# A change to a kernel

A Trainium2 kernel in Tile. Each change is traced through the code before it is run; then its result is given, and at the end why.

## The inputs

From the reference program:

~~~python
D_MODEL = 1024
BATCH = 1
SEQ = 1024
DEPTH = 1
MLA_HEADS = 8
MLA_Q_RANK = 384
MLA_KV_RANK = 256
MLA_NOPE = 64
MLA_ROPE = 32
MLA_V = 64
MLA_SCALE = 1.0 / math.sqrt(MLA_NOPE + MLA_ROPE)
ROPE_THETA = 10000.0
FOX_HEADS = 8
FOX_DIM = 64
FOX_SCALE = 1.0 / math.sqrt(FOX_DIM)
D_FF = 2816
CONV_WIDTH = 3
BLOCK_Q = 128
EPS = 1e-6
N_ADA = 6
IN_SPLITS = (
    MLA_Q_RANK,
    MLA_KV_RANK,
    MLA_ROPE,
    FOX_HEADS * FOX_DIM,
    FOX_HEADS * FOX_DIM,
    FOX_HEADS * FOX_DIM,
    FOX_HEADS,
    D_MODEL,
    D_MODEL,
)
D_IN = sum(IN_SPLITS)
IN_OFFSETS = tuple(int(v) for v in np.cumsum(IN_SPLITS)[:-1])
kernel_name = "hybrid_mla_fox_convffn_adaln"
_drawn_inputs = setup_inputs
def setup_inputs(seed: int = 0) -> dict:
    key = jax.random.key(seed)
    ks = jax.random.split(key, 24)
    nrm = lambda k, shape, fan: jax.random.normal(k, shape, jnp.float32) * (fan ** -0.5)
    L = DEPTH
    x = jax.random.normal(ks[0], (BATCH, SEQ, D_MODEL), jnp.float32)
    c = jax.random.normal(ks[1], (BATCH, D_MODEL), jnp.float32)
    offsets = jax.random.randint(ks[2], (BATCH, 1), 0, 4096, dtype=jnp.int32)
    positions = offsets + jnp.arange(SEQ, dtype=jnp.int32)[None, :]
    return {
        "x": x,
        "c": c,
        "positions": positions,
        "w_ada": 0.5 * nrm(ks[3], (L, D_MODEL, N_ADA * D_MODEL), D_MODEL),
        "b_ada": 0.01 * jax.random.normal(ks[4], (L, N_ADA * D_MODEL), jnp.float32),
        "norm_mix_g": 1.0 + 0.1 * jax.random.normal(ks[5], (L, D_MODEL), jnp.float32),
        "w_in": nrm(ks[6], (L, D_MODEL, D_IN), D_MODEL),
        "q_norm_g": 1.0 + 0.1 * jax.random.normal(ks[7], (L, MLA_Q_RANK), jnp.float32),
        "w_uq": nrm(ks[8], (L, MLA_Q_RANK, MLA_HEADS * (MLA_NOPE + MLA_ROPE)), MLA_Q_RANK),
        "kv_norm_g": 1.0 + 0.1 * jax.random.normal(ks[9], (L, MLA_KV_RANK), jnp.float32),
        "w_ukv": nrm(ks[10], (L, MLA_KV_RANK, MLA_HEADS * (MLA_NOPE + MLA_V)), MLA_KV_RANK),
        "b_forget": jax.random.uniform(ks[11], (L, FOX_HEADS), jnp.float32, 1.0, 6.0),
        "w_o_mla": nrm(ks[12], (L, MLA_HEADS * MLA_V, D_MODEL), MLA_HEADS * MLA_V),
        "w_o_fox": nrm(ks[13], (L, FOX_HEADS * FOX_DIM, D_MODEL), FOX_HEADS * FOX_DIM),
        "w_out": nrm(ks[14], (L, D_MODEL, D_MODEL), D_MODEL),
        "norm_ffn_g": 1.0 + 0.1 * jax.random.normal(ks[15], (L, D_MODEL), jnp.float32),
        "w_up": nrm(ks[16], (L, D_MODEL, 2 * D_FF), D_MODEL),
        "conv_w": nrm(ks[17], (L, CONV_WIDTH, 2 * D_FF), CONV_WIDTH),
        "conv_b": 0.01 * jax.random.normal(ks[18], (L, 2 * D_FF), jnp.float32),
        "w_down": nrm(ks[19], (L, D_FF, D_MODEL), D_FF),
        "norm_final_g": 1.0 + 0.1 * jax.random.normal(ks[20], (D_MODEL,), jnp.float32),
    }
def setup_inputs(seed=0):
    import zlib
    import numpy as np
    out = dict(_drawn_inputs(seed))
    spreads = {}
    factors = {'b_ada': 6.231,
     'norm_mix_g': 5.39,
     'q_norm_g': 8.0,
     'w_uq': 3.321,
     'kv_norm_g': 8.0,
     'conv_b': 42.141,
     'norm_ffn_g': 4.031}
    for name, (base, spread) in spreads.items():
        noise = np.random.default_rng([zlib.crc32(name.encode()), seed]).standard_normal(out[name].shape)
        drawn = base * np.exp(spread * noise) if base else spread * noise
        out[name] = __import__('jax').numpy.asarray(drawn.astype(out[name].dtype))
    for name, factor in factors.items():
        out[name] = (out[name] * factor).astype(out[name].dtype)
    return out
~~~

## The kernel

This version passes the check below. Parts that the changes do not touch are left out, as marked.

~~~python
import math
import numpy as np
import concourse.bass as bass
from concourse import mybir
from concourse.masks import make_identity
F32 = mybir.dt.float32
R32 = mybir.dt.float32r
BF16 = mybir.dt.bfloat16
I32 = mybir.dt.int32
AF = mybir.ActivationFunctionType
ALU = mybir.AluOpType
AX = mybir.AxisListType
PSUM = bass.MemoryType.PSUM
DRAM = bass.MemoryType.DRAM
P = 128
S = 1024
D = 1024
NT = S // P
KD = D // P
DFF = 2816
NJ = DFF // P
# ... lines 22 to 27 stand in the diff
def short_parts(value, bits, n):
    parts, rest = [], value
    for _ in range(n - 1):
        e = math.floor(math.log2(abs(rest)))
        q = 2.0 ** (e - bits + 1)
        part = math.floor(rest / q) * q
        parts.append(part)
        rest -= part
    parts.append(float(np.float32(rest)))
    return parts
class Pool:
    def __init__(self, tc, name, side=None, space=None):
        kw = {} if space is None else {"space": space}
        if side is not None:
            kw["side"] = side
        self.cm = tc.tile_pool(name=name, bufs=1, reuse_waits="tile", **kw)
        self.pool = self.cm.__enter__()
        self.name = name
        self.n = 0
    def __call__(self, shape, dt, tag, bufs=1):
        self.n += 1
        return self.pool.tile(list(shape), dt, tag=tag, name=f"{self.name}_{tag}_{self.n}", bufs=bufs)
    def close(self):
        self.cm.__exit__(None, None, None)
class Block:
    def __init__(self, tc, a):
        self.tc, self.nc, self.a = tc, tc.nc, a
    def dma(self, out, in_):
        out, in_ = (x.bitcast(F32) if x.dtype == R32 else x for x in (out, in_))
        self.nc.sync.dma_start(out, in_)
    def hi_act(self, out, in_, scale=1.0):
        self.nc.scalar.activation(out, in_, AF.Copy, scale=scale)
# ... lines 60 to 63 left out
    def lo_dve(self, out, in_, hi):
        self.nc.vector.tensor_tensor(out=out, in0=in_, in1=f32(hi), op=ALU.subtract)
    def lo_pool(self, out, in_, hi):
        self.nc.gpsimd.tensor_tensor(out=out, in0=in_, in1=f32(hi), op=ALU.subtract)
    def lo_scaled(self, out, in_, scale, hi):
        self.nc.vector.scalar_tensor_tensor(out=out, in0=in_, scalar=scale, in1=f32(hi), op0=ALU.mult, op1=ALU.subtract)
    def mm3(self, ps, lh, ll, rh, rl, start, stop, onto=False):
        mm = self.nc.tensor.matmul
        mm(ps, lhsT=lh, rhs=rh, start=start, stop=False, skip_group_check=onto)
        mm(ps, lhsT=lh, rhs=rl, start=False, stop=False, skip_group_check=onto)
        mm(ps, lhsT=ll, rhs=rh, start=False, stop=stop, skip_group_check=onto)
    def rstd(self, pool, ss, n, tag="rstd"):
        nc = self.nc
        v = pool([P, 4], F32, tag, 4)
        nc.vector.tensor_scalar(out=v[:, 0:1], in0=ss, scalar1=1.0 / n, scalar2=EPS, op0=ALU.mult, op1=ALU.add)
# ... lines 79 to 82 left out
        nc.vector.scalar_tensor_tensor(out=v[:, 3:4], in0=v[:, 2:3], scalar=1.5, in1=v[:, 1:2], op0=ALU.add, op1=ALU.mult)
        return v[:, 3:4]
    def build(self):
        tc = self.tc
        self.const = Pool(tc, "const", "left")
        self.small = Pool(tc, "small", "left")
        self.wr = Pool(tc, "wr", "left")
        self.dram = Pool(tc, "dram", space=DRAM)
        self.pairs = [(0, p) for p in range(4)] + [(1, p) for p in range(4)]
        self.ops, self.vals = {}, {}
        self.constants()
        self.scratch()
        self.ps = Pool(tc, "ps0", space=PSUM)
        self.modulated_input()
        self.project_dense()
        self.ps.close()
        self.attention()
        for name, phase in (("ps2", self.mix_and_up), ("ps3", self.ffn_down)):
# ... lines 101 to 107 stand in the diff
        self.ident = c([P, P], F32, "ident")
        make_identity(nc, self.ident)
        self.identb = c([P, P], BF16, "identb")
        nc.vector.tensor_copy(self.identb, self.ident)
        mask = self.wr([P, 1024], F32, "wr", 2)[:, :P]
        nc.gpsimd.memset(mask, 0.0)
        nc.gpsimd.affine_select(out=mask, in_=mask, pattern=[[-1, P]], compare_op=ALU.is_ge, fill=-1e30, base=0, channel_multiplier=1)
        self.maskb = c([P, P], BF16, "maskb")
        nc.vector.tensor_copy(self.maskb, mask)
        ones = self.wr([P, 1024], F32, "wr", 2)[:, :P]
        nc.vector.memset(ones, 1.0)
        self.ones_r = c([P, P], R32, "ones")
        nc.vector.tensor_copy(self.ones_r, ones)
        self.ones = f32(self.ones_r)
    def scratch(self):
        d = self.dram
        self.d_rope = d([2, P, S], F32, "rope")
        self.d_krope = d([32, 2, S], F32, "krope")
        self.d_qx = d([8, 4, S], F32, "qx")
        self.d_kx = d([8, 4, S], F32, "kx")
        self.d_mq = [d([P, 2, S], F32, f"mq{p}") for p in range(4)]
        self.d_mr = [d([P, 2, S], F32, f"mr{p}") for p in range(2)]
        self.d_mk = [d([P, 2, S], F32, f"mk{p}") for p in range(4)]
        self.d_v = [d([P, NT, 8, P], F32, f"v{b}") for b in range(2)]
        self.d_gate = [d([P, S], F32, f"gate{k}") for k in range(16)]
        self.d_o = [d([P, S], F32, f"o{k}") for k in range(8)]
        self.d_acc = [d([P, D], F32, f"acc{k}") for k in range(6)]
        self.d_row = d([1, D], F32, "row")
        self.d_x1 = [d([P, D], F32, f"x1{k}") for k in range(NT)]
        self.d_act = [d([P, S], F32, f"act{j}") for j in range(NJ)]
    def columns(self, st):
        nc, a, ps, small = self.nc, self.a, self.ps, self.small
        crow = st([KD, P], F32, "crow")
# ... lines 141 to 145 left out
        pt, pp = ps([P, 512], F32, "tr", 2), ps([P, 512], F32, "trl", 2)
        nc.tensor.transpose(pt[:, 0:KD], crow, self.ident[:KD, :KD])
        nc.tensor.transpose(pp[:, 0:NT], prow, self.ident[:NT, :NT])
        sig = st([P, KD], F32, "sig")
        nc.scalar.activation(sig, self.ones[:, 0:KD], AF.Sigmoid)
        nc.scalar.activation(sig, pt[:, 0:KD], AF.Sigmoid)
        self.cact = small([P, KD], F32, "cact")
        nc.vector.tensor_tensor(out=self.cact, in0=pt[:, 0:KD], in1=sig, op=ALU.mult)
# ... lines 154 to 156 left out
    def rope_tables(self, st, pos):
        nc, ps = self.nc, self.ps
# ... lines 159 to 169 left out
        for big, parts in ((two_pi * 65536.0, short_parts(two_pi * 65536.0, 11, 4)), (two_pi, short_parts(two_pi, 8, 5))):
            nc.vector.tensor_scalar(out=n, in0=ang, scalar1=1.0 / big, scalar2=magic, op0=ALU.mult, op1=ALU.add)
# ... lines 172 to 185 left out
        for which, src in ((0, self.cos), (1, self.sin)):
# ... lines 187 to 192 left out
            for h in range(2):
                pt = ps([P, 512], F32, "tr", 2)
                for t in range(4):
                    nc.tensor.transpose(pt[:, t * P : (t + 1) * P], wide[:, 4 * h + t].rearrange("p a b c -> p (a b c)"), self.ident)
                nc.scalar.activation(tab[:, h * 512 : (h + 1) * 512], pt, AF.Copy)
            self.dma(self.d_rope[which], tab)
    def ada_group(self, g, pool, dst, load, wide, gain=None, bufs=2):
        nc, a, ps = self.nc, self.a, self.ps
        bb = pool([1, D], F32, "brow", bufs)
        self.dma(bb, a["b_ada"][0:1, g * D : (g + 1) * D])
        halves = [slice(0, 512), slice(512, 1024)]
        one = self.ones[0:1, :]
        if gain is not None:
            gg = pool([1, D], F32, "grow", 1)
            self.dma(gg, gain)
            for sl in halves:
                p = ps([P, 512], F32, "mm", 4)
                nc.tensor.matmul(p, lhsT=one, rhs=gg[:, sl], start=True, stop=True)
                nc.scalar.activation(dst[:, sl], p, AF.Copy)
        sums = [ps([P, 512], F32, "mm", 4) for _ in halves]
        for p, sl in zip(sums, halves):
            nc.tensor.matmul(p, lhsT=one, rhs=bb[:, sl], start=True, stop=False)
        acc = pool([P, D], F32, "acc", bufs)
        for k in range(KD):
            w = load()
            self.dma(w, a["w_ada"][0, k * P : (k + 1) * P, g * D : (g + 1) * D])
            if k == 0:
                nc.vector.tensor_scalar(out=acc, in0=w, scalar1=self.cact[:, 0:1], scalar2=None, op0=ALU.mult)
            elif k % 2 == 0:
                nc.vector.scalar_tensor_tensor(out=acc, in0=w, scalar=self.cact[:, k : k + 1], in1=acc, op0=ALU.mult, op1=ALU.add)
            else:
                for p, sl in zip(sums, halves):
                    nc.tensor.matmul(p, lhsT=wide[:, k // 2, :], rhs=w[:, sl], start=False, stop=False)
        for sl in halves:
            p = sums.pop(0)
            nc.tensor.matmul(p, lhsT=self.ones, rhs=acc[:, sl], start=False, stop=True)
            if gain is not None:
                nc.vector.scalar_tensor_tensor(out=dst[:, sl], in0=p, scalar=1.0, in1=dst[:, sl], op0=ALU.add, op1=ALU.mult)
            else:
                nc.scalar.activation(dst[:, sl], p, AF.Copy)
    def late_rows(self, pool):
        nc, a = self.nc, self.a
        for g in (2, 4, 3, 5):
            for h in range(2):
                sl = slice(h * 512, (h + 1) * 512)
                acc = pool([P, 512], F32, "acc")
                for k in range(KD):
                    w = pool([P, 512], F32, "lw", 2)
                    self.dma(w, a["w_ada"][0, k * P : (k + 1) * P, g * D + h * 512 : g * D + (h + 1) * 512])
                    nc.gpsimd.tensor_scalar(out=acc if k == 0 else w, in0=w, scalar1=self.cact[:, k : k + 1], scalar2=1.0, op0=ALU.mult, op1=ALU.mult)
                    if k > 0:
                        nc.gpsimd.tensor_tensor(out=acc, in0=acc, in1=w, op=ALU.add)
                    yield
                w = pool([P, 512], F32, "lw", 2)[0:1]
                self.dma(w, a["b_ada"][0:1, g * D + h * 512 : g * D + (h + 1) * 512])
                nc.gpsimd.tensor_tensor(out=acc[0:1], in0=acc[0:1], in1=w, op=ALU.add)
                self.dma(self.d_acc[g][:, sl], acc)
    def late_row(self, g, pool, dst, tag="raw"):
        nc, a = self.nc, self.a
        acc = pool([P, D], F32, tag, 4)
        self.dma(acc, self.d_acc[g])
        hi = pool([P, D], F32, tag, 4).bitcast(R32)
        self.hi_act(hi, acc)
        lo = acc.bitcast(R32)
        self.lo_dve(lo, acc, hi)
        if g == 4:
# ... lines 259 to 265 stand in the diff
                nc.vector.scalar_tensor_tensor(out=dst[:, sl], in0=p, scalar=1.0, in1=dst[:, sl], op0=ALU.add, op1=ALU.mult)
            else:
                nc.scalar.activation(dst[:, sl], p, AF.Copy)
    def to_feature_major(self, src, nk, hi, lo, t, ps, tag="tr"):
        nc = self.nc
        for b in range(0, nk, 4):
            m = min(4, nk - b)
            pt = ps([P, 512], F32, tag, 2)
            for k in range(m):
                nc.tensor.transpose(pt[:, k * P : (k + 1) * P], src[:, (b + k) * P : (b + k + 1) * P], self.ident)
            sl = (slice(None), slice(b, b + m), slice(t * P, (t + 1) * P))
            v = pt[:, : m * P].rearrange("p (k n) -> p k n", n=P)
            self.hi_act(hi[sl], v)
            self.lo_dve(lo[sl], v, hi[sl])
    def modulated_input(self):
        nc, tc, a, ps = self.nc, self.tc, self.a, self.ps
        self.kvp = Pool(tc, "kvp", "right")
        wl = Pool(tc, "wl", "right")
        st = Pool(tc, "st", "right")
        pos = self.columns(st)
        g_row, s_row = st([P, D], F32, "grow"), st([P, D], F32, "srow")
        ad = Pool(tc, "ada", "left")
        hx = Pool(tc, "hx", "right")
        load = lambda: ad([P, D], F32, "wada", 6)
        xs = []
        def load_x(t):
            xt = hx([P, D], F32, "x", 3)
            self.dma(xt, a["x"][0, t * P : (t + 1) * P, :])
            xs.append(xt)
# ... lines 295 to 297 left out
        self.ada_group(1, ad, g_row, load, wide, a["norm_mix_g"][0:1, :])
        load_x(0)
        self.ada_group(0, ad, s_row, load, wide)
        ad.close()
        wc_h, wc_l = wl([P, KD, 296], R32, "wch"), wl([P, KD, 296], R32, "wcl")
        fv_h, fv_l = wl([P, KD, 512], R32, "fvh"), wl([P, KD, 512], R32, "fvl")
        wf = st([P, KD, 8], F32, "wf")
        self.dma(wf, a["w_in"][0, :, C_FL : C_FL + 8].rearrange("(k p) n -> p k n", p=P))
        self.hi_act(wc_h[:, :, 288:], wf)
        self.lo_dve(wc_l[:, :, 288:], wf, wc_h[:, :, 288:])
        for c0, n, hi, lo in ((C_KV, 288, wc_h, wc_l), (C_FV, 512, fv_h, fv_l)):
            for k in range(0, KD, 2):
                w = self.wr([P, 1024], F32, "wr", 2)[:, : 2 * n].rearrange("p (k n) -> p k n", n=n)
                self.dma(w, a["w_in"][0, k * P : (k + 2) * P, c0 : c0 + n].rearrange("(k p) n -> p k n", p=P))
                self.hi_act(hi[:, k : k + 2, :n], w)
                (self.lo_dve if k % 4 and c0 == C_FV else self.lo_pool)(lo[:, k : k + 2, :n], w, hi[:, k : k + 2, :n])
                if (c0, k) in ((C_KV, 6), (C_FV, 2)):
                    load_x(len(xs))
        kg = st([P, 256], F32, "kg")
        self.dma(kg, a["kv_norm_g"][0:1, :].to_broadcast([P, 256]))
        self.kr = self.small([P, NT, 32], F32, "kr")
        self.fl = self.small([P, NT, 8], F32, "fl")
        self.hp = Pool(tc, "hT", "left")
        self.hT_hi, self.hT_lo = self.hp([P, KD, S], R32, "hi"), self.hp([P, KD, S], R32, "lo")
        self.kv_hi, self.kv_lo = self.kvp([P, 2, S], R32, "kvh"), self.kvp([P, 2, S], R32, "kvl")
        def modulated(t):
            if t >= 3:
                load_x(t)
            xt = xs[t]
            sq = hx([P, D], BF16, "sqh", 1)
            ss = self.small([P, 1], F32, "ss", 4)
            nc.scalar.activation(sq, xt, AF.Square, accum_out=ss)
            r = self.rstd(self.small, ss, D)
            h = hx([P, D], F32, "h", 2)
            nc.vector.scalar_tensor_tensor(out=h, in0=xt, scalar=r, in1=g_row, op0=ALU.mult, op1=ALU.mult)
            (nc.vector if t < 4 else nc.gpsimd).tensor_tensor(out=h, in0=h, in1=s_row, op=ALU.add)
            return h
# ... lines 335 to 353 left out
    def rank_weights(self, pool, k0):
        tiles = []
        for k in range(k0, k0 + 4, 2):
            w = self.wr([P, 1024], F32, "wr", 2)[:, :768].rearrange("p (k n) -> p k n", n=384)
            self.dma(w, self.a["w_in"][0, k * P : (k + 2) * P, 0:384].rearrange("(k p) n -> p k n", p=P))
            hi, lo = pool([P, 2, 384], R32, f"wqh{k}"), pool([P, 2, 384], R32, f"wql{k}")
# ... lines 360 to 364 left out
        pq = self.ps([P, 512], F32, "mm", 4)[:, :n]
        sl = slice(t * P, (t + 1) * P)
# ... lines 367 to 384 left out
    def project_dense(self):
        nc, tc, a, ps = self.nc, self.tc, self.a, self.ps
# ... lines 387 to 398 left out
            pq = ps([P, 512], F32, "mm", 4)
# ... lines 400 to 466 left out
        self.waiting, self.quota = self.filler_plan()
# ... lines 468 to 472 left out
        first = [self.ops[0, h] for h in range(2)]
# ... lines 474 to 487 left out
    def mla_weights(self, parts, name, nk, n):
        for k in range(nk):
# ... lines 490 to 492 left out
            for c0, c1, o0 in ((0, 64, 0), (64, n, 512)):
                vh, vl = (x[:, k, o0 : o0 + 8 * (c1 - c0)].rearrange("p (h c) -> p h c", c=c1 - c0) for x in parts)
                self.hi_act(vh, w[:, :, c0:c1])
                (self.lo_dve if name == "w_ukv" and c0 else self.lo_pool)(vl, w[:, :, c0:c1], vh)
    def rope_keys(self, pool):
        nc, ps = self.nc, self.ps
        V = nc.vector.tensor_tensor
# ... lines 500 to 502 left out
        V(out=ro[:, :, 0:16], in0=k1, in1=self.cos, op=ALU.mult)
        V(out=tmp, in0=k2, in1=self.sin, op=ALU.mult)
        V(out=ro[:, :, 0:16], in0=ro[:, :, 0:16], in1=tmp, op=ALU.subtract)
        V(out=ro[:, :, 16:32], in0=k2, in1=self.cos, op=ALU.mult)
        V(out=tmp, in0=k1, in1=self.sin, op=ALU.mult)
        V(out=ro[:, :, 16:32], in0=ro[:, :, 16:32], in1=tmp, op=ALU.add)
        for h in range(2):
            pt = ps([P, 512], F32, "tr", 2)
# ... lines 511 to 516 left out
    def forget_rows(self, ln):
        nc, ps = self.nc, self.ps
        V, T = nc.vector.tensor_tensor, nc.vector.tensor_scalar
        bf = ln([P, 384], F32, "cn", 2)[:, :8]
        self.dma(bf, self.a["b_forget"][0:1, :].to_broadcast([P, 8]))
        sh = [P, NT, 8]
        z, e, s, q = (ln(sh, F32, n) for n in ("z", "e", "s", "q"))
        V(out=z, in0=self.fl, in1=bf.rearrange("p (o h) -> p o h", o=1).to_broadcast(sh), op=ALU.add)
        T(out=e, in0=z, scalar1=-1.0, scalar2=None, op0=ALU.mult)
        V(out=e, in0=e, in1=z, op=ALU.max)
# ... lines 527 to 529 left out
        V(out=s, in0=s, in1=e, op=ALU.mult)
        V(out=q, in0=s, in1=s, op=ALU.mult)
# ... lines 532 to 536 left out
        V(out=e, in0=e, in1=s, op=ALU.mult)
        T(out=z, in0=z, scalar1=0.0, scalar2=None, op0=ALU.min)
        V(out=z, in0=z, in1=e, op=ALU.subtract)
        f = ln([8, 2, S], R32, "f8")
        lf, fc = f32(f[:, 0, :]), f32(f[:, 1, :])
        for h in range(2):
            pt = ps([P, 512], F32, "tr", 2)
# ... lines 544 to 556 left out
    def halves(self, w, n=2):
        out = []
        for i in range(n):
            hi, lo = self.ws([P, 512], R32, "wh", 4), self.ws([P, 512], R32, "wl", 4)
# ... lines 561 to 583 left out
    def fox_items(self, n):
        p = self.pairs[n][1]
        def use(which, scale):
            def run(ps, sl):
# ... lines 588 to 595 left out
                for h in range(2):
                    r = slice(64 * h, 64 * h + 64)
                    dst = self.ops[n, h][which]
# ... lines 599 to 624 left out
    def logits(self, b, ops, i):
        nc = self.nc
        mm = nc.tensor.matmul
# ... lines 628 to 659 left out
    def transposed(self, probs, j, g):
# ... lines 661 to 663 left out
        pt = self.psA([P, 512], F32, "pt", 2)
        if last:
            self.diagonals.append(self.diagonals.pop(0))
            hi, lo = self.diagonals[0]
        else:
            hi, lo = self.att([P, 512], R32, "pth", 2), self.att([P, 512], R32, "ptl", 2)
# ... lines 670 to 677 left out
    def weighted(self, o, v, group, first, last):
        mm = self.nc.tensor.matmul
        hi, lo, order = group
# ... lines 681 to 706 left out
        self.ws = Pool(tc, "ws", "right")
# ... lines 708 to 757 left out
        self.gate = op([P, S], F32, "gate")
# ... lines 759 to 764 left out
    def first_filler(self):
        c0, use = self.waiting.pop(0)
# ... lines 767 to 769 left out
        def split():
            self.hi_act(x[:, 0, :], w)
            self.lo_pool(x[:, 1, :], w, x[:, 0, :])
        return split
    def refill(self):
        if self.waiting:
            c0, use = self.waiting.pop(0)
            self.loaded.append((self.columns_of(self.a["w_in"][0, :, c0 : c0 + P]), use))
    def begin(self):
        self.running, self.quarters = self.projected(self.loaded.pop(0)), 8
    def fill(self):
        if self.running is None:
# ... lines 782 to 787 left out
    def step(self, idx, v, h, j, slot, nxt, quota):
# ... lines 789 to 791 left out
        late = nxt is not None and nxt[1:] == (0, 0)
        logits_at = [G - 1, G - 1] if late else [0, min(1, G - 1)]
        slots = max(2, G)
        take = [quota // slots + (i >= slots - quota % slots) for i in range(slots)]
        new = []
        for g in range(G):
            self.weighted(o, v, self.grouped.pop(0), g == 0, g == G - 1)
            self.transpose_ahead(idx + 1)
            for e in range(2):
                if logits_at[e] == g and nxt is not None:
                    new.append(self.logits_of(nxt, e))
                if e == 0 or G == 1:
                    for _ in range(take.pop(0)):
# ... lines 805 to 807 left out
        r = slice(64 * h, 64 * h + 64)
# ... lines 809 to 811 left out
        nc.scalar.activation(sb, o[64:128, :], AF.Copy)
        nc.vector.tensor_tensor(out=sb, in0=o[0:64, :], in1=sb, op=ALU.add)
        if j % 2 == 1:
            self.dma(self.d_o[slot][r, (j - 1) * 256 : (j + 1) * 256], self.osb[r, :])
    def transpose_ahead(self, limit):
        while self.to_transpose and len(self.grouped) < 2 and self.to_transpose[0][0] <= limit:
            idx, j, g = self.to_transpose.pop(0)
            self.grouped.append(self.transposed(self.probs[idx], j, g))
    def mix_and_up(self):
        nc, tc, a, ps = self.nc, self.tc, self.a, self.ps
        self.cwp = Pool(tc, "cw", "left")
        yp = Pool(tc, "y", "left")
        gm = yp([P, D], F32, "gm")
        y = [[yp([P, KD, 512], R32, f"y{c}{h}") for h in range(2)] for c in range(2)]
        op, oh, ol = self.op, self.oh, self.ol
        for d in range(KD):
            cols = slice(d * P, (d + 1) * P)
            w = self.wr([P, 1024], F32, "wr", 2)
            for b, name in ((0, "w_o_mla"), (1, "w_o_fox")):
                self.dma(w[:, b * 512 : (b + 1) * 512].rearrange("p (k n) -> p k n", n=P), a[name][0, :, cols].rearrange("(k p) n -> p k n", p=P))
            wk = self.by_k(self.halves(w))
            gates = {}
            for b in (0, 1):
                if 8 * b + d == 15:
                    gates[b] = self.gate
                else:
                    gates[b] = op([P, S], F32, "raw", 4)
                    self.dma(gates[b], self.d_gate[8 * b + d])
                    nc.scalar.activation(gates[b], gates[b], AF.Sigmoid)
# ... lines 841 to 847 stand in the diff
                nc.vector.tensor_tensor(out=gates[0][:, sl], in0=gates[0][:, sl], in1=gates[1][:, sl], op=ALU.add)
                self.hi_act(y[c][0][:, d, :], gates[0][:, sl])
                self.lo_dve(y[c][1][:, d, :], gates[0][:, sl], y[c][0][:, d, :])
            for late, g in ((1, 5), (3, 2)):
                if d == late:
                    self.late_row(g, op, gm)
                    if g == 5:
                        self.dma(self.d_row, gm[0:1, :])
        rows = self.wr([P, 1024], F32, "wr", 2)[: 2 * NJ, :512].rearrange("j (w p) -> j w p", w=4)
# ... lines 857 to 867 stand in the diff
        gf, sf = (gx([P, D], F32, n) for n in ("gf", "sf"))
        raw = gx([P, KD, 512], F32, "raw")
        groups = [(half, slice(n * 512, (n + 1) * 512)) for half in range(2) for n in range(2)]
        todo = [(g, k) for g in range(4) for k in range(0, KD, 2)]
        ahead = []
        def load():
# ... lines 874 to 880 stand in the diff
            self.dma(self.d_x1[t], x)
            h = gx([P, D], F32, "h", 4)
            ss = self.small([P, 1], F32, "ss", 4)
            nc.scalar.activation(h, x, AF.Square, accum_out=ss)
            r = self.rstd(self.small, ss, D)
            nc.vector.scalar_tensor_tensor(out=h, in0=x, scalar=r, in1=gf, op0=ALU.mult, op1=ALU.mult)
# ... lines 887 to 893 stand in the diff
        def first_chunk(t, h):
            for b in range(2):
                v = turned(t, h, b)
                sl = (slice(None), slice(4 * b, 4 * b + 4), slice(t * P, (t + 1) * P))
                nc.scalar.activation(raw[sl], v, AF.Copy)
                self.hi_act(b1[0][sl], v)
# ... lines 900 to 909 stand in the diff
                if k % 2 == 0:
                    load()
                held.append(ahead.pop(0))
                if k in (0, KD - 2):
                    continue
                for i in range(4):
                    ts = slice(i * P, (i + 1) * P)
# ... lines 917 to 925 stand in the diff
            if g % 2 == 0:
                for t in range(4 * half, 4 * half + 4):
                    xs.append(gx([P, D], F32, "x", 4))
# ... lines 929 to 938 stand in the diff
        def second_chunk(t, h):
            b12, b22 = (turned(t, h, b) for b in range(2))
            cs = slice((t - 4) * P, (t - 3) * P)
            x, z = (gx([P, D], F32, "x", 4).rearrange("p (i k n) -> p i k n", i=2, n=P) for _ in range(2))
            v = {"N1": x[:, 0], "T2": x[:, 1], "N3": z[:, 0], "N4": z[:, 1]}
            V = nc.vector.tensor_tensor
            nc.scalar.activation(v["N3"], b22, AF.Copy)
            V(out=v["N1"], in0=raw[:, 0:4, cs], in1=b12, op=ALU.subtract)
            V(out=v["T2"], in0=b22, in1=v["N1"], op=ALU.add)
            V(out=v["N3"], in0=b12, in1=v["N3"], op=ALU.subtract)
            nc.gpsimd.tensor_tensor(out=v["N4"], in0=raw[:, 4:8, cs], in1=v["T2"], op=ALU.subtract)
            v["B22"] = b22
            for n in names:
# ... lines 952 to 1089 stand in the diff
            self.mm3(acc[t], ah[:, ts], al[:, ts], wh, wl, k == 0, k == NJ - 1)
        def half_squares(t, n):
            sq = dn([P, 512], BF16, "sqb", 1)
            ss = self.small([P, 1], F32, f"sq{n}", 8)
            nc.scalar.activation(sq, x2[t][:, n * 512 : (n + 1) * 512], AF.Square, accum_out=ss)
# ... lines 1095 to 1102 stand in the diff
        self.dma(gl, a["norm_final_g"].rearrange("(o d) -> o d", o=1).to_broadcast([P, D]))
        for group in ((6, 7, 2, 3), (0, 1, 4, 5)):
            for k in range(2):
                for t in group:
# ... lines 1107 to 1120 stand in the diff
            for k in range(2):
                product(acc, t, NJ - 2 + k, held[k])
        first = []
        for t in range(NT):
            nc.vector.tensor_tensor(out=x2[t][:, ns], in0=acc[t], in1=x2[t][:, ns], op=ALU.add)
            first.append(half_squares(t, 0))
        ns = slice(512, 1024)
        acc = [ps([P, 512], F32, f"mm{t}") for t in range(NT)]
        tail = 4
        for k in range(0, NJ - tail, 2):
            held = pair_of(k) if k else ahead
            if k // 2 < NT:
                x = x2[k // 2][:, 0:512]
                nc.gpsimd.tensor_tensor(out=x, in0=x, in1=gl[:, 0:512], op=ALU.mult)
            for i, t in ((i, t) for t in range(NT) for i in range(2)) if k == 0 else ((i, t) for i in range(2) for t in range(NT)):
                product(acc, t, k + i, held[i])
        held = [x for k in range(NJ - tail, NJ, 2) for x in pair_of(k)]
        for t in range(NT):
            for i in range(tail):
                product(acc, t, NJ - tail + i, held[i])
            nc.vector.tensor_tensor(out=x2[t][:, ns], in0=acc[t], in1=x2[t][:, ns], op=ALU.add)
            ss = half_squares(t, 1)
            nc.vector.tensor_tensor(out=ss, in0=ss, in1=first[t], op=ALU.add)
            r = self.rstd(self.small, ss, D)
            lower, upper = x2[t][:, 0:512], x2[t][:, ns]
            nc.scalar.activation(lower, lower, AF.Copy, scale=r)
            nc.vector.scalar_tensor_tensor(out=upper, in0=upper, scalar=r, in1=gl[:, ns], op0=ALU.mult, op1=ALU.mult)
            self.dma(a["out"][0, t * P : (t + 1) * P, 0:512], lower)
# ... lines 1149 to 1155 stand in the diff
    import concourse.bacc as bacc
    import concourse.tile as tile
    nc = bacc.Bacc("TRN2", target_bir_lowering=False, num_devices=1)
    a = {}
    for name in _INS:
        shape, dtype = shapes[name]
        a[name] = nc.dram_tensor(f"in_{name}_dram", shape, mybir.dt.from_np(dtype), kind="ExternalInput").ap()
    a["out"] = nc.dram_tensor("out_0_dram", (1, S, D), F32, kind="ExternalOutput").ap()
    with tile.TileContext(nc) as tc:
        Block(tc, a).build()
    return nc
def kernel(**inputs):
# ... lines 1168 to 1172 left out
~~~

## The check

Each version is built for the chip and then run in the instruction-level simulator with its race detector on. The run must end, and the outputs must be finite and agree with the reference within bounds. A version can fail by a data race, a semaphore race, a deadlock, NaN or inf, wrong values, a read of memory that it has not written, or a refusal by the build. The simulator fills memory that was never written with NaN and refuses most reads of bytes that still belong to an earlier tile. Tile gives a tile its slot at its first write; tiles of one tag take their slots in the order in which the code first writes them, while other ready work may be reordered; a deadlock over slots is found when the kernel is built. The race detector takes semaphore waits and drains, with what follows from them, as order. Queue order serves between TensorE's matmuls and transposes, except in the row-tile case below; on another engine it does not order a compute instruction's write after an earlier compute instruction's read, whatever the distance. It also counts as data races, when nothing orders them, two engines on one PSUM bank and 32-partition quadrant, reads included; two matmuls from different row tiles of one tiling mode into one bank and quadrant; and two Pool instructions in which different Q7 cores both read or both write the same 16 partitions, the cores being counted from each operand's start partition. A wait on an engine's compute instruction covers its earlier compute instructions. Most reads of SBUF or PSUM bytes last written under another tensor's name are refused, padding included.

## Change 1, to the kernel above

~~~diff
--- before.py
+++ after.py
@@ -22,6 +22,7 @@
 EPS = 1e-6
 MLA_SCALE = 1.0 / math.sqrt(96.0)
 FOX_SCALE = 0.125
+HALVES = slice(0, 512), slice(512, 1024)
 C_CQ, C_KV, C_FQ, C_FK, C_FV, C_FL, C_GM, C_GF = 0, 384, 672, 1184, 1696, 2208, 2216, 3240
 def f32(ap):
     return ap.bitcast(F32)
@@ -101,7 +102,7 @@
             self.ps = Pool(tc, name, space=PSUM)
             phase()
             self.ps.close()
-        for p in (self.ws, self.dram, self.cwp, self.wr, self.small, self.const):
+        for p in (self.dram, self.cwp, self.wr, self.small, self.const):
             p.close()
     def constants(self):
         nc, c = self.nc, self.const
@@ -259,7 +260,7 @@
             self.dma(dst, a["norm_ffn_g"][0:1, :].to_broadcast([P, D]))
         for h in range(2):
             sl = slice(h * 512, (h + 1) * 512)
-            p = self.ps([P, 512], F32, "mm", 8)
+            p = self.ps([P, 512], F32, "mm", 5)
             for i, part in enumerate((hi, lo)):
                 nc.tensor.matmul(p, lhsT=self.ones_r, rhs=part[:, sl], start=i == 0, stop=i == 1)
             if g == 4:
@@ -841,7 +842,7 @@
             for c in range(2):
                 sl = slice(c * 512, (c + 1) * 512)
                 for b in (0, 1):
-                    pm = ps([P, 512], F32, "mm", 8)
+                    pm = ps([P, 512], F32, *(("mm", 5), ("sd", 3))[b])
                     for k in range(4):
                         self.mm3(pm, *wk(4 * b + k), oh[:, 4 * b + k, sl], ol[:, 4 * b + k, sl], k == 0, k == 3)
                     nc.vector.tensor_tensor(out=gates[b][:, sl], in0=pm, in1=gates[b][:, sl], op=ALU.mult)
@@ -857,11 +858,13 @@
         self.dma(rows[:, 0:3, :], a["conv_w"][0].rearrange("w (j p) -> j w p", p=P))
         self.dma(rows[:, 3, :], a["conv_b"][0].rearrange("(j p) -> j p", p=P))
         self.cw = self.cwp([P, 4, 2 * NJ], F32, "cw")
-        pt = ps([P, 512], F32, "mm", 8)
+        pt = ps([P, 512], F32, "mm", 5)
         for i in range(4):
             nc.tensor.transpose(pt[:, i * 44 : (i + 1) * 44], rows[:, i, :], self.ident[:44, :44])
         nc.vector.tensor_copy(self.cw, pt[:, :176].rearrange("p (w j) -> p w j", w=4))
         op.close()
+        self.ws.close()
+        wx = Pool(tc, "wx", "left")
         self.h2p = h2p = Pool(tc, "h2", "right")
         b1 = [h2p([P, KD, 512], R32, f"b1{i}") for i in range(2)]
         gx = Pool(tc, "gx", "right")
@@ -874,7 +877,7 @@
             if todo:
                 g, k = todo.pop(0)
                 ns = groups[g][1]
-                ahead.extend(self.scaled_rows(a["w_out"], k, ns, gm[:, ns]))
+                ahead.extend(self.scaled_rows(a["w_out"], k, ns, gm[:, ns], lambda: (lambda w: (w[:, 0:512], w[:, 512:1024]))(wx([P, 1024], R32, "w", 9))))
         def residual(x, acc, ns):
             nc.vector.tensor_tensor(out=x[:, ns], in0=acc, in1=x[:, ns], op=ALU.add)
         def modulated(t, x):
@@ -887,7 +890,7 @@
             (nc.gpsimd if t in (1, 3, 5) else nc.vector).tensor_tensor(out=h, in0=h, in1=sf, op=ALU.add)
             return h
         def turned(t, h, b):
-            pt = ps([P, 512], F32, "mm", 8)
+            pt = ps([P, 512], F32, "mm", 5)
             for k in range(4):
                 nc.tensor.transpose(pt[:, k * P : (k + 1) * P], h[:, (4 * b + k) * P : (4 * b + k + 1) * P], self.ident)
             return pt.rearrange("p (k n) -> p k n", n=P)
@@ -900,10 +903,10 @@
                 self.lo_dve(b1[1][sl], v, b1[0][sl])
         load()
         hs, xs = [], []
-        for g, (half, ns) in enumerate(groups):
+        for g, (half, ns) in enumerate(groups[:3]):
             if g % 2 == 0:
                 xs = []
-            acc = [ps([P, 512], F32, "mm", 8) for _ in range(4)]
+            acc = [ps([P, 512], F32, *(("sd", 3) if g != 1 and i < 3 else ("mm", 5))) for i in range(4)]
             for k in range(KD):
                 if k in (0, KD - 2):
                     held = []
@@ -917,9 +920,8 @@
                     for e, (hi, lo) in enumerate(held, k + 1 - len(held)):
                         self.mm3(acc[i], y[half][0][:, e, ts], y[half][1][:, e, ts], hi, lo, e == 0, e == KD - 1)
                 held = []
-                if 8 * (g - 2) + k in (3, 5, 7, 9):
-                    i = (3, 5, 7, 9).index(8 * (g - 2) + k)
-                    first_chunk(i, hs[i])
+                if g == 2 and k in (2, 3, 4, 5):
+                    first_chunk(k - 2, hs[k - 2])
             if g == 0:
                 self.late_row(4, gx, gf, "x")
                 self.late_row(3, gx, sf, "x")
@@ -929,10 +931,20 @@
                     self.dma(xs[-1], a["x"][0, t * P : (t + 1) * P, :])
             for x, p in zip(xs, acc):
                 residual(x, p, ns)
-            if g % 2 == 1:
-                hs += [modulated(4 * half + i, x) for i, x in enumerate(xs)]
+            if g == 1:
+                hs += [modulated(i, x) for i, x in enumerate(xs)]
+        for _ in range(3):
+            load()
+        for i, x in enumerate(xs):
+            acc = ps([P, 512], F32, "mm", 5)
+            ts = slice(i * P, (i + 1) * P)
+            for k, (hi, lo) in enumerate(ahead):
+                self.mm3(acc, y[1][0][:, k, ts], y[1][1][:, k, ts], hi, lo, k == 0, k == KD - 1)
+            residual(x, acc, groups[3][1])
+            hs.append(modulated(4 + i, x))
+        wx.close()
         yp.close()
-        self.tp = tp = Pool(tc, "t", "left")
+        self.uw_t = tp = Pool(tc, "t", "left")
         names = ("B22", "N1", "T2", "N3", "N4")
         tt = {n: [tp([P, 4, 512], R32, f"{n}{i}") for i in range(2)] for n in names}
         self.right = {n: [x[:, 4 * i : 4 * i + 4, :] for x in b1] for i, n in enumerate(("B11", "B21"))} | tt
@@ -952,138 +964,148 @@
                 hi, lo = (y[:, :, cs] for y in tt[n])
                 self.hi_act(hi, v[n])
                 (self.lo_pool if n == "N4" else self.lo_dve)(lo, v[n], hi)
-        early = 4
+        self.uw1 = Pool(tc, "uw1", "left")
         first = []
-        for j in range(early):
-            first.append(self.begin_products(j))
-            second_chunk(4 + j, hs[4 + j])
+        operands = [self.gate_operands(j) for j in range(2)]
+        for t in range(4, 8):
+            second_chunk(t, hs[t])
+        for j in range(2):
+            x1 = ps([P, 512], F32, "mm", 5)
+            self.product(x1, operands[j][1], "B11", True)
+            first.append((operands[j], x1, self.seed(x1, -1.0)))
+        for j in range(2):
+            self.product(first[j][1], operands[j][2], "B21", False)
         gx.close()
         self.ffn_up(first)
-    def scaled_rows(self, w_dram, k, cols, gain):
+    def scaled_rows(self, w_dram, k, cols, gain, room):
         w = self.wr([P, 1024], F32, "wr", 2).rearrange("p (i n) -> p i n", i=2)
         self.dma(w, w_dram[0, k * P : (k + 2) * P, cols].rearrange("(i p) n -> p i n", p=P))
         out = []
         for i in range(2):
             x = w[:, i, :]
             self.nc.gpsimd.tensor_tensor(out=x, in0=x, in1=gain, op=ALU.mult)
-            hi, lo = self.ws([P, 512], R32, "wh", 4), self.ws([P, 512], R32, "wl", 4)
+            hi, lo = room()
             self.hi_act(hi, x)
             self.lo_dve(lo, x, hi)
             out.append((hi, lo))
         return out
-    def up_raw(self, j):
-        out = []
-        for b in range(2):
-            c0 = b * DFF + j * P
-            w = self.wr([P, 1024], F32, "wr", 2)
-            self.dma(w.rearrange("p (k n) -> p k n", n=P), self.a["w_up"][0, :, c0 : c0 + P].rearrange("(k p) n -> p k n", p=P))
-            out.append(w)
+    def up_raw(self, j, b):
+        c0 = b * DFF + j * P
+        w = self.wr([P, 1024], F32, "wr", 2)
+        self.dma(w.rearrange("p (k n) -> p k n", n=P), self.a["w_up"][0, :, c0 : c0 + P].rearrange("(k p) n -> p k n", p=P))
+        return w
+    def gate_operands(self, j):
+        g = self.up_raw(j, 0)
+        hi, lo = self.uw1([P, 1024], R32, "gh", 2), self.uw1([P, 1024], R32, "gl", 2)
+        self.hi_act(hi, g)
+        self.lo_dve(lo, g, hi)
+        return [g] + [(hi[:, h], lo[:, h]) for h in HALVES]
+    def operands(self, j, gate):
+        V, uw = self.nc.vector.tensor_tensor, self.uw
+        g, a11, a12 = gate
+        v = self.up_raw(j, 1)
+        lower, upper = HALVES
+        x, z = (uw([P, 1024], F32, "s", 2) for _ in range(2))
+        xh, xl, zh, zl = (uw([P, 1024], R32, tag, 3) for tag in ("sh", "sl", "sh", "sl"))
+        V(out=x[:, lower], in0=v[:, lower], in1=v[:, upper], op=ALU.add)
+        V(out=x[:, upper], in0=g[:, lower], in1=v[:, lower], op=ALU.add)
+        self.hi_act(xh, x)
+        V(out=z[:, lower], in0=x[:, lower], in1=g[:, lower], op=ALU.add)
+        V(out=z[:, upper], in0=z[:, lower], in1=g[:, upper], op=ALU.add)
+        self.hi_act(zh, z)
+        vh, vl = uw([P, 512], R32, "vh", 2), uw([P, 512], R32, "vl", 2)
+        self.hi_act(vh, v[:, upper])
+        self.lo_dve(xl, x, xh)
+        self.lo_dve(zl, z, zh)
+        self.lo_dve(vl, v[:, upper], vh)
+        s1, s3, s2, s4 = ((hi[:, h], lo[:, h]) for hi, lo in ((xh, xl), (zh, zl)) for h in HALVES)
+        return a11, a12, (vh, vl), s1, s2, s3, s4
+    def seed(self, bank, scale):
+        out = self.ps([P, 512], F32, "sd", 3)
+        self.nc.scalar.activation(out, bank, AF.Copy, scale=scale)
         return out
-    def split(self, x):
-        hi, lo = self.ws([P, 512], R32, "wh", 4), self.ws([P, 512], R32, "wl", 4)
-        self.hi_act(hi, x)
-        self.lo_dve(lo, x, hi)
-        return hi, lo
     def product(self, acc, left, right, first):
         wh, wl = left
         xh, xl = self.right[right]
         for k in range(4):
             ks = slice(k * P, (k + 1) * P)
             self.mm3(acc, wh[:, ks], wl[:, ks], xh[:, k, :], xl[:, k, :], first and k == 0, first and k == 3, not first)
-    def begin_products(self, j):
-        g, v = self.up_raw(j)
-        a11, a12 = (self.split(g[:, i * 512 : (i + 1) * 512]) for i in range(2))
-        x1 = self.ps([P, 512], F32, "mm", 8)
-        self.product(x1, a11, "B11", True)
-        c1 = self.tp([P, 512], F32, "c1", 4)
-        self.nc.scalar.activation(c1, x1, AF.Copy)
-        self.product(x1, a12, "B21", False)
-        return x1, c1
-    def sums(self, g, v):
-        V = self.nc.vector.tensor_tensor
-        x, z = (self.uw([P, 1024], F32, "s", 2) for _ in range(2))
-        lo_half, hi_half = slice(0, 512), slice(512, 1024)
-        V(out=x[:, lo_half], in0=v[:, lo_half], in1=v[:, hi_half], op=ALU.add)
-        V(out=x[:, hi_half], in0=g[:, lo_half], in1=v[:, lo_half], op=ALU.add)
-        V(out=z[:, lo_half], in0=x[:, lo_half], in1=g[:, lo_half], op=ALU.add)
-        V(out=z[:, hi_half], in0=z[:, lo_half], in1=g[:, hi_half], op=ALU.add)
-        out = []
-        for s in (x, z):
-            hi, lo = self.uw([P, 1024], R32, "sh", 2), self.uw([P, 1024], R32, "sl", 2)
-            self.hi_act(hi, s)
-            self.lo_dve(lo, s, hi)
-            out += [(hi[:, h], lo[:, h]) for h in (lo_half, hi_half)]
-        return out[0], out[2], out[1], out[3]
     def conv(self, u, dst, jj):
         nc, cw = self.nc, self.cw
         nc.scalar.activation(dst, u, AF.Identity, bias=cw[:, 3, jj : jj + 1], scale=cw[:, 2, jj : jj + 1])
         for tap, back in ((1, 1), (0, 2)):
             nc.vector.scalar_tensor_tensor(out=dst[:, back:], in0=u[:, : S - back], scalar=cw[:, tap, jj : jj + 1], in1=dst[:, back:], op0=ALU.mult, op1=ALU.add)
     def ffn_up(self, first):
-        nc, ps = self.nc, self.ps
-        self.uw = Pool(self.tc, "uw", "left")
-        self.up = up = Pool(self.tc, "up", "right")
+        nc, ps, tc = self.nc, self.ps, self.tc
+        self.uw = Pool(tc, "uw", "left")
+        up = Pool(tc, "up", "right")
         V = nc.vector.tensor_tensor
-        c0, c1_ = slice(0, 512), slice(512, 1024)
+        lower, upper = HALVES
+        bank = lambda: ps([P, 512], F32, "mm", 5)
+        def copied(x, dst=None):
+            if dst is None:
+                dst = up([P, 512], F32, "c", 3)
+            nc.scalar.activation(dst, x, AF.Copy)
+            return dst
+        ahead = self.operands(0, first[0][0])
         for j in range(NJ):
-            bank = lambda: ps([P, 512], F32, "mm", 8)
-            g, v = self.up_raw(j)
+            a11, a12, a22, s1, s2, s3, s4 = ahead
+            if j + 1 < NJ:
+                ahead = self.operands(j + 1, first[j + 1][0] if j + 1 < len(first) else self.gate_operands(j + 1))
             if j < len(first):
-                x1, c1 = first[j]
+                _, x1, x6 = first[j]
             else:
-                a11, a12 = (self.split(g[:, i * 512 : (i + 1) * 512]) for i in range(2))
                 x1 = bank()
                 self.product(x1, a11, "B11", True)
-                c1 = self.tp([P, 512], F32, "c1", 4)
-                nc.scalar.activation(c1, x1, AF.Copy)
-            s1, s2, s3, s4 = self.sums(g, v)
-            a22 = self.split(v[:, 512:1024])
-            x5, x7 = bank(), bank()
+                x6 = self.seed(x1, -1.0)
+            x5 = bank()
             self.product(x5, s1, "N1", True)
-            c5 = up([P, 512], F32, "c", 4)
-            nc.scalar.activation(c5, x5, AF.Copy)
-            self.product(x7, s3, "N3", True)
-            c7 = up([P, 512], F32, "c", 4)
-            nc.scalar.activation(c7, x7, AF.Copy)
-            nc.gpsimd.tensor_tensor(out=c7, in0=c7, in1=c5, op=ALU.subtract)
+            c5 = copied(x5)
+            self.product(x6, s2, "T2", False)
+            x7 = self.seed(x6, 1.0)
+            t = copied(x6)
+            ug, uv = up([P, S], F32, "u", 5), up([P, S], F32, "u", 5)
             if j >= len(first):
                 self.product(x1, a12, "B21", False)
-            ug, uv = up([P, S], F32, "u", 5), up([P, S], F32, "u", 5)
-            nc.scalar.activation(ug[:, c0], x1, AF.Copy)
-            x6 = bank()
-            self.product(x6, s2, "T2", True)
-            V(out=c1, in0=x6, in1=c1, op=ALU.subtract)
-            V(out=uv[:, c1_], in0=c1, in1=c7, op=ALU.add)
+            copied(x1, ug[:, lower])
+            self.product(x7, s3, "N3", False)
+            V(out=uv[:, upper], in0=x7, in1=c5, op=ALU.subtract)
             self.product(x5, s4, "B22", False)
-            V(out=ug[:, c1_], in0=x5, in1=c1, op=ALU.subtract)
+            V(out=ug[:, upper], in0=x5, in1=t, op=ALU.subtract)
             self.product(x7, a22, "N4", False)
-            V(out=uv[:, c0], in0=x7, in1=c1, op=ALU.add)
-            act, sg, vc = (up([P, S], F32, "u", 5) for _ in range(3))
+            copied(x7, uv[:, lower])
+            if j == NJ - 1:
+                self.uw.close()
+                self.uw1.close()
+                self.begin_down()
+            act, vc = up([P, S], F32, "u", 5), up([P, S], F32, "u", 5)
             self.conv(ug, act, j)
-            nc.scalar.activation(sg, act, AF.Sigmoid)
-            nc.gpsimd.tensor_tensor(out=act, in0=act, in1=sg, op=ALU.mult)
+            nc.scalar.activation(act, act, AF.Silu)
             self.conv(uv, vc, NJ + j)
             V(out=act, in0=act, in1=vc, op=ALU.mult)
             self.dma(self.d_act[j], act)
-        self.uw.close()
-        self.up.close()
-        self.tp.close()
+        up.close()
         self.h2p.close()
+    def split_act(self, pool, k, bufs):
+        ah, al = pool([P, S], R32, "ah", bufs), pool([P, S], R32, "al", bufs)
+        act = self.ahp([P, S], F32, "act", 2)
+        self.dma(act, self.d_act[k])
+        self.hi_act(ah, act)
+        self.lo_dve(al, act, ah)
+        return ah, al
+    def begin_down(self):
+        self.ahp, self.ws = Pool(self.tc, "ahp", "left"), Pool(self.tc, "wd", "left")
+        self.gain0 = self.ahp([P, 512], F32, "gf")
+        self.dma(self.gain0, self.d_row[:, 0:512].to_broadcast([P, 512]))
+        self.down_room = lambda: (self.ws([P, 512], R32, "wh", 4), self.ws([P, 512], R32, "wl", 4))
+        weights = self.scaled_rows(self.a["w_down"], 0, slice(0, 512), self.gain0, self.down_room)
+        self.held = [(self.split_act(self.ahp, k, 2), weights.pop(0)) for k in range(2)]
     def ffn_down(self):
         nc, tc, a, ps = self.nc, self.tc, self.a, self.ps
-        self.ahp = Pool(tc, "ahp", "left")
-        gain0 = self.ahp([P, 512], F32, "gf")
-        self.dma(gain0, self.d_row[:, 0:512].to_broadcast([P, 512]))
+        gain0, split_act, held = self.gain0, self.split_act, self.held
         dn = Pool(tc, "dn", "right")
         x2 = [dn([P, D], F32, f"x2{t}") for t in range(NT)]
         gain1, gl = dn([P, 512], F32, "gf"), dn([P, D], F32, "gl")
-        def split_act(pool, k, bufs):
-            ah, al = pool([P, S], R32, "ah", bufs), pool([P, S], R32, "al", bufs)
-            act = self.ahp([P, S], F32, "act", 4)
-            self.dma(act, self.d_act[k])
-            self.hi_act(ah, act)
-            self.lo_dve(al, act, ah)
-            return ah, al
         def product(acc, t, k, operands):
             (ah, al), (wh, wl) = operands
             ts = slice(t * P, (t + 1) * P)
@@ -1095,8 +1117,6 @@
             return ss
         ns = slice(0, 512)
         acc = [ps([P, 512], F32, f"mm{t}") for t in range(NT)]
-        weights = self.scaled_rows(a["w_down"], 0, ns, gain0)
-        held = [(split_act(self.ahp, k, 2), weights.pop(0)) for k in range(2)]
         for t in range(NT):
             self.dma(x2[t], self.d_x1[t])
         self.dma(gain1, self.d_row[:, 512:1024].to_broadcast([P, 512]))
@@ -1107,14 +1127,14 @@
                     product(acc, t, k, held[k])
         for k in range(2, NJ):
             if k % 2 == 0:
-                weights = self.scaled_rows(a["w_down"], k, ns, gain0)
+                weights = self.scaled_rows(a["w_down"], k, ns, gain0, self.down_room)
             held[k % 2] = split_act(self.ahp, k, 2), weights.pop(0)
             for t in range(NT if k < NJ - 2 else 0):
                 product(acc, t, k, held[k % 2])
         an = Pool(tc, "an", "left")
         def pair_of(k):
             pool = self.ahp if k % 4 else an
-            weights = self.scaled_rows(a["w_down"], k, slice(512, 1024), gain1)
+            weights = self.scaled_rows(a["w_down"], k, slice(512, 1024), gain1, self.down_room)
             return [(split_act(pool, k + i, 2), weights[i]) for i in range(2)]
         ahead = pair_of(0)
         for t in range(NT):
@@ -1149,7 +1169,9 @@
             self.dma(a["out"][0, t * P : (t + 1) * P, ns], upper)
         dn.close()
         an.close()
+        self.ws.close()
         self.ahp.close()
+        self.uw_t.close()
 _INS = ["x", "c", "positions", "w_ada", "b_ada", "norm_mix_g", "w_in", "q_norm_g", "w_uq", "kv_norm_g", "w_ukv", "b_forget",
         "w_o_mla", "w_o_fox", "w_out", "norm_ffn_g", "w_up", "conv_w", "conv_b", "w_down", "norm_final_g"]
 def program(shapes):
~~~

### Trace

1. The diff, in order.
- `HALVES` is a new module constant, a tuple of two slices.
- `build` no longer closes `self.ws`; `mix_and_up` now closes it after `op.close()`.
- PSUM tag `mm` goes from 8 to 5 banks, and a new tag `sd` takes 3. Users include `late_row`, `pm`, the conv-weight transposes, `turned` and `acc`.
- A new pool `wx` (left) has tag `w`, 9 x 4 KiB, and holds the split `w_out` rows.
- The loop covers three groups, and the fourth is done per token tile.
- `first_chunk` moves to g == 2, k = 2..5.
- Pool `t` becomes `self.uw_t` and stays open to the end of `ffn_down`; tag `c1` goes.
- Pool `uw1` holds `gh`, `gl`, 2 each. `gate_operands(0)` and `gate_operands(1)` run before the second chunks.
- `scaled_rows` takes a `room` callable.
- `up_raw` loads one half. `operands` builds the sums in `uw`.
- `seed` writes an `sd` bank with ScalarE, and `product` accumulates onto it.
- `ffn_up` is reordered with one j ahead, uses Silu, and calls `begin_down` at the last j.
- `ffn_down` takes `held`, `gain0` and `split_act` from self; `act` has 2 buffers; the closes change.

2. Closing `ws` early. The old `build` closed `ws` after both phases, while `h2p`, `gx`, `up` and `dn` opened and closed above it on the right. After `op.close()` it is therefore the top of that side. `self.ws` is next used by `down_room`, after `begin_down` rebinds it. Nothing between calls `halves`, so stack order holds.

3. PSUM total and the mixing loop. 5 + 3 = 8 banks. Each d and c takes one `mm` and one `sd` tile, each consumed by its own multiply, and 16 `sd` tiles pass over 3 slots. In g = 0 the tiles `sd`, `sd`, `sd`, `mm` are live while `late_row` takes `mm`, leaving 4. In g = 1 four `mm` tiles are live. In g = 2 one `mm` tile is live beside those of `turned`. This closes.

4. Does the load order of `ahead` still match? One load precedes the loop, and 4 per group follow: 13 loads, 26 row tiles. 24 pops leave 2, namely group 3, k = 0 and 1. Three more loads give 8 entries, k = 0..7, which `enumerate(ahead)` walks. With 9 slots, tile 31 needs tile 22, whose matmuls stand in g = 2. `hs[4]` reuses the `h` slot of `hs[0]`, whose `turned` reads stand in g = 2, k = 2. No cycle here.

5. Is the non-zero seed legal? `seed` writes by ScalarE into `sd`, then `product(x6, s2, "T2", False)` runs with `start=False`. The Trainium skill's PSUM page says an engine write leaves the written bits alone, and that a matmul without the first flag adds only where a bit is set. All three `sd` banks were covered, 128 partitions by 512 columns, by `pm` and by g = 0 and g = 2. No `start=True` enters `sd` afterwards; starting groups go to `mm`, another bank. The bits stay set, so the seed is added to. The algebra is x6 = T2 part − x1, and x7 = x6 + N3 part; `uv` upper = x7 − c5, `ug` upper = x5 − t with t = x6, and `uv` lower = x7 + N4 part. The old code had c1 = x6 − x1 and c7 = x7 − x5, so upper was c1 + c7, `ug` upper was x5 − c1, and lower was x7 + N4 + c1. The same values result.

6. The `sd` ring in `ffn_up`. x6(0), x6(1) and x7(0) take slots 0, 1, 2. x7(1) can take the slot of x6(0), already read by x7(0)'s seed and by `t`. x6(2) can take the slot of x7(0), read in j = 0. Slots turn over.

7. Space at its widest, in `ffn_up`: `t` 80, `uw1` 16, `uw` 8 + 12 + 12 + 4 + 4 = 40, `up` 6 + 20 = 26, `b1` 32, `wr` 8, in all 202 KiB = 206,848 bytes. Const adds 1,536 and `cw` 704, giving 209,088. The printed `small` tiles `cact`, `kr` and `fl` add 1,312, making 210,400 of about 212,800 bytes before the few narrow columns. Some `small` tiles lie in left-out lines, so the exact margin is not formable; no overflow is shown.

8. The `wr` ring. `up_raw` does `w = self.wr([P, 1024], F32, "wr", 2)`: two slots. `gate_operands` does `g = self.up_raw(j, 0)` and returns `[g] + ...`, so raw g outlives the call. The line `operands = [self.gate_operands(j) for j in range(2)]` first writes g(0), then g(1). Both slots are then taken. The second chunks and the B11 and B21 products use no `wr` tile.

9. Who reads g(0) last? In `ffn_up`, `ahead = self.operands(0, first[0][0])` unpacks `g, a11, a12 = gate`, and then `v = self.up_raw(j, 1)` asks for a third `wr` tile. Its DMA is its first write, and its slot must come from g(0) or g(1). Yet g(0) is still read by `V(out=x[:, upper], in0=g[:, lower], in1=v[:, lower], op=ALU.add)`, which needs v(0). It is also read by `V(out=z[:, lower], ..., in1=g[:, lower])` and the `z[:, upper]` line, both behind x, which needs v(0). So g(0) is not released before v(0) lands.

10. Can g(1) free the other slot? Its readers after the split are in `operands(1, first[1][0])`, which also use v(1), a `wr` tile written after v(0). So g(1) is not free before v(0) either. Could reordering help? Tiles of one tag are first written in code order, and the reads of g depend on v by data.

11. Would the steady state be sound? At j + 1 = 2 the code calls `gate_operands(2)` and then `operands(2, ...)`: g(2) and v(2), two slots, and both are released by the sums. Only the two gates loaded ahead create the cycle, but that start is unconditional.

12. The rest. `begin_down` closes `uw`, then `uw1`, above `t`; it reads `d_act[0]` and `d_act[1]`, written in j = 0 and 1. Final closes go `an`, `ws`, `ahp`, `uw_t`, which is the left order reversed. `act` with 2 slots is consumed within each `split_act`. No other fault appears.

13. Weighing: the seeds and the ring of `sd` hold, and space is tight but not shown to overflow. The `wr` cycle, v(0) waiting on g(0) and g(0)'s readers waiting on v(0) with g(1) in the other slot, is met on every schedule. The forecast is a slot deadlock reported as the kernel is built.

Verdict before the run: it deadlocks (chance of passing: 4 in 100).

### Result

The version deadlocked.

~~~text
DeadlockException: Deadlock detected!
Tile wr_wr_79_9444 (needed by I-9445, InstDMACopy from kernel.py::58) is waiting for a slot of tag 'wr' of pool 'wr' (bufs=2); all of that tag's slots are held by wr_wr_77_9263, wr_wr_78_9269.
If the tiles on a line above must be live at the same time, raise bufs= for their tag or give some of them another tag.
  line 1192, in kernel: nc = program({n: (v.shape, v.dtype) for n, v in arrays.items()})
  line 1186, in program: with tile.TileContext(nc) as tc:
~~~

## Trying a fix

Steps 8 to 10 of the trace found this fault. In the message, `wr_wr_77_9263` and `wr_wr_78_9269` are g(0) and g(1), and `wr_wr_79_9444` is v(0), whose load I-9445 gets neither slot of `bufs=2`. A repair must free one raw gate before v(0); a third 4 KiB slot would overrun step 7's total.

~~~diff
--- before.py
+++ after.py
@@ -1004,4 +1004,6 @@
         V, uw = self.nc.vector.tensor_tensor, self.uw
         g, a11, a12 = gate
+        if j == 1:
+            g = self.up_raw(j, 0)
         v = self.up_raw(j, 1)
         lower, upper = HALVES
~~~

The first g(1) is now read only by its split, so its slot passes to v(0). The sums of j = 0 then free both slots for the reloaded g(1) and for v(1), and later pairs follow in turn. No bytes of SBUF are added; one load is repeated. The open risks are ones the deadlock hid: the seeded PSUM sums, and `Silu`. Chance of passing: 77 in 100.

The patched version passed the check.

The run confirms that freeing the first g(1) after its split ends the deadlock; it was not run on a chip. The patch cures the fault at the cost of one repeated load of g(1).

"A repair must free one raw gate before v(0)" is too strict: g(1) could instead be loaded after v(0). "The sums of j = 0 then free both slots" is false for v(0), which the split into `vh` and `vl` also reads.

## Why change 1 failed

The rule is that a slot is taken at a tile's first write, in code order within the tag, and is given back after its last use. The first write and the code order come from the check's text. The kernel before the change was protected because `begin_products` used g only for splits, and `ffn_up` loaded both halves again for the sums.

On a chip. The build stops while the instructions are being ordered, so no program exists and nothing reaches a chip.

The trace in hindsight. The forecast was right, and by the real cause; steps 8 to 10 decided it, and they hold. Two details are false. Step 11 says that the sums release both slots, but v(2), like v(0), is also read by the split into `vh` and `vl`; that split asks for no further `wr` tile. Step 12 says that `begin_down` closes `uw` and `uw1`, but `ffn_up` closes both at `j == NJ - 1`, just before it calls `self.begin_down()`. The order of the closes is as step 12 gives it, so nothing in the forecast changes.

The recounts agree: 13 loads and 26 row tiles with 24 popped, 8 PSUM banks, and 202 KiB, or 210,400 bytes with the printed small tiles. Step 7's margin rests on left-out lines, as it says, and step 2's stack order rests partly on unseen pool openings. The patched version keeps the seeds, the `sd` ring, the pool order and the space layout, so the doubts of steps 2 to 7 and 12 are settled for the check.

To carry over. When a change loads tiles ahead and returns the raw tile for later use, count the live tiles of that tag against its `bufs` at the next request, and check whether the readers that would free a slot need the tile being requested.
